# A change to a kernel

A Trainium2 kernel in raw Bass. Each change is traced through the code before it is run; then its result is given, and at the end why.

## The inputs

From the reference program:

~~~python
D_MODEL = 1024
BATCH = 1
SEQ = 256
DEPTH = 2
HEAD_DIM = 64
DIL_PATTERNS = ((128, 1), (512, 4), (2048, 16))
DIL_HEADS_PER_GROUP = 4
DIL_HEADS = len(DIL_PATTERNS) * DIL_HEADS_PER_GROUP
DIL_QBLOCK = 64
NA_HEADS = 8
GRID_W = 64
NA_ROWS_MAX = 8
NA_COLS = 16
NA_QCOLS = 16
D_FF = 2816
ROPE_THETA = 10000.0
RMS_EPS = 1e-6
NEG_INF = -1e30
DIL_QKV = 3 * DIL_HEADS * HEAD_DIM
NA_QKV = 3 * NA_HEADS * HEAD_DIM
IN_WIDTH = DIL_QKV + NA_QKV + 2 * D_MODEL
kernel_name = 'hybrid_dilated_neighbourhood_macaron'
_drawn_inputs = setup_inputs
def setup_inputs(seed: int = 0) -> dict:
    key = jax.random.key(seed)
    ks = jax.random.split(key, 14)
    f32 = jnp.float32
    def normal(k, shape, scale):
        return jax.random.normal(k, shape, f32) * scale
    def gain(k, shape):
        return 1.0 + 0.05 * jax.random.normal(k, shape, f32)
    return {
        'x': normal(ks[0], (BATCH, SEQ, D_MODEL), 1.0),
        'ffn1_norm': gain(ks[1], (DEPTH, D_MODEL)),
        'ffn1_w_up': normal(ks[2], (DEPTH, D_MODEL, 2 * D_FF), D_MODEL ** -0.5),
        'ffn1_w_down': normal(ks[3], (DEPTH, D_FF, D_MODEL), D_FF ** -0.5),
        'mix_norm': gain(ks[4], (DEPTH, D_MODEL)),
        'w_in': normal(ks[5], (DEPTH, D_MODEL, IN_WIDTH), D_MODEL ** -0.5),
        'na_rel_bias': normal(ks[6], (DEPTH, NA_HEADS, 2 * NA_ROWS_MAX - 1, 2 * NA_COLS - 1), 0.1),
        'w_branch_a': normal(ks[7], (DEPTH, DIL_HEADS_PER_GROUP * HEAD_DIM, D_MODEL), (DIL_HEADS_PER_GROUP * HEAD_DIM) ** -0.5),
        'w_branch_b': normal(ks[8], (DEPTH, NA_HEADS * HEAD_DIM, D_MODEL), (NA_HEADS * HEAD_DIM) ** -0.5),
        'w_out': normal(ks[9], (DEPTH, D_MODEL, D_MODEL), D_MODEL ** -0.5),
        'ffn2_norm': gain(ks[10], (DEPTH, D_MODEL)),
        'ffn2_w_up': normal(ks[11], (DEPTH, D_MODEL, 2 * D_FF), D_MODEL ** -0.5),
        'ffn2_w_down': normal(ks[12], (DEPTH, D_FF, D_MODEL), D_FF ** -0.5),
        'final_norm': gain(ks[13], (D_MODEL,)),
    }
def setup_inputs(seed=0):
    import zlib
    import numpy as np
    out = dict(_drawn_inputs(seed))
    spreads = {}
    factors = {'mix_norm': 3.63, 'na_rel_bias': 3.984}
    for name, (base, spread) in spreads.items():
        noise = np.random.default_rng([zlib.crc32(name.encode()), seed]).standard_normal(out[name].shape)
        drawn = base * np.exp(spread * noise) if base else spread * noise
        out[name] = jnp.asarray(drawn.astype(out[name].dtype))
    for name, factor in factors.items():
        out[name] = (out[name] * factor).astype(out[name].dtype)
    return out
~~~

## The kernel

This version passes the check below. Parts that the changes do not touch are left out, as marked.

~~~python
from contextlib import ExitStack
import concourse.bass as bass
import numpy as np
from concourse import mybir
ALU = mybir.AluOpType
ACT = mybir.ActivationFunctionType
F32 = mybir.dt.float32
F32R = mybir.dt.float32r
P = 128
SEQ = 256
TT = SEQ // P
D = 1024
KT = D // P
DEPTH = 2
D_FF = 2816
HD = 64
HALF = HD // 2
# ... lines 18 to 21 left out
NA_HEADS = 8
HEADS = DIL_HEADS + NA_HEADS
GRID_W = 64
NA_COLS = 16
REL_ROWS, REL_COLS = 15, 31
DIL_W = DIL_HEADS * HD
STRIDE = DIL_PATTERNS[1][1]
RUN = SEQ // STRIDE
# ... lines 30 to 35 left out
NB = 512
UNIT = 2048
RING = 3
FC = 256
CHUNKS = D_FF // FC
F_UNITS = 3 * CHUNKS
M_UNITS = 30
L_UNITS = 2 * F_UNITS + M_UNITS
F1_AT, M_AT, F2_AT = 0, F_UNITS, F_UNITS + M_UNITS
assert F_UNITS % RING == 0 and M_UNITS % RING == 0
PHASES = 3
# ... lines 47 to 49 left out
V_AT, VC_AT, NQ_AT, G_AT, BA_AT, BB_AT, O_AT = 6, 8, 9, 15, 23, 24, 26
# ... lines 51 to 57 left out
C_SIN = C_COS + TT * HALF
C_IDENT = C_SIN + TT * HALF
C_ALL = C_IDENT + P
# ... lines 61 to 78 left out
def build(nc, x_in, gains, w_up, w_down, w_in, rel_bias, w_a, w_b, w_out, consts, out):
    bias_rows = nc.dram_tensor("bias_rows", [DEPTH, P, NA_HEADS, BIAS_ROWS, GRID_W], F32, kind="Internal").ap()
    with ExitStack() as ctx:
        def sb(name, shape, dt=F32):
            return ctx.enter_context(nc.sbuf_tensor(name, shape, dt))
        def sem(name):
            return ctx.enter_context(nc.semaphore(name))
        raw = [sb(f"raw{i}", [P, UNIT]) for i in range(RING)]
        w_hi = [sb(f"w_hi{i}", [P, UNIT], F32R) for i in range(RING)]
# ... lines 88 to 93 stand in the diff
        kT = sb("kT", [P, PAIRS, SEQ])
        v = sb("v", [P, TT, HEADS * HD])
        qk_raw = sb("qk_raw", [P, TT, NB])
        gates = sb("gates", [P, TT, 2 * D])
        bias = sb("bias", [P, NA_HEADS, BIAS_ROWS, GRID_W])
        cst = sb("cst", [P, C_ALL])
        hT_hi = sb("hT_hi", [P, 2, SEQ], F32R)
        hT_lo = sb("hT_lo", [P, 2, SEQ], F32R)
# ... lines 102 to 115 left out
        wait_carrier = sb("wait_carrier", [P, 1])
        credits = sb("credits", [P, 2 * RING])
        flat_gates = gates[:, :, :].rearrange("p t n -> p (t n)")
        xg = flat_gates[:, 0:TT * D].rearrange("p (t n) -> p t n", t=TT)
# ... lines 120 to 130 left out
        na_mask = cst[:, C_NAMASK:C_COS]
        cos = cst[:, C_COS:C_SIN].rearrange("p (t d) -> p t d", t=TT)
        sin = cst[:, C_SIN:C_IDENT].rearrange("p (t d) -> p t d", t=TT)
        ident = cst[:, C_IDENT:C_ALL]
        mean_sq4, rstd, half_rstd, half_rstd2, minus_half, eps4 = (stat[:, i, :] for i in range(6))
# ... lines 136 to 142 stand in the diff
        SC = (6, 7)
        PT, OB = 2, 3
        YT = (6, 7, 2)
# ... lines 146 to 162 stand in the diff
        xg_ready = sem("xg_ready")
        xT_done = sem("xT_done")
        xT_hi = sem("xT_hi")
        xT_lo = sem("xT_lo")
        squares_done = sem("squares_done")
# ... lines 168 to 171 left out
        up_done = sem("up_done")
# ... lines 173 to 214 left out
        GROUP4 = ((0, 0), (1, 0), (0, 1), (1, 1))
        GROUP_END = ((0, 0), (0, 1), (1, 0), (1, 1))
        LAST = DEPTH * PHASES
        def groups(ph):
            return GROUP_END if ph == LAST else GROUP4
        def residues(rows):
            return rows.rearrange("(j r) d -> r j d", r=STRIDE)
        def stream_part(tile, r):
            at = r * RUN % P
            return tile[at:at + RUN, r * RUN // P, :]
        def yT_parts(yT, j):
            dst = yT[:, 2 * j:2 * j + 2, :]
            src = bank[YT[j]][:, :].rearrange("p (f s) -> p f s", f=2)
            if j == 0:
                return dst, src
            return dst.rearrange("p f (r j) -> p f r j", r=STRIDE), src.rearrange("p f (j r) -> p f r j", r=STRIDE)
        def keys(h):
            return P if GROUP_HEADS <= h < DIL_HEADS else SEQ
# ... lines 233 to 238 stand in the diff
            def unit(n, slot, parts):
# ... lines 240 to 247 stand in the diff
                    to = place[:, :].rearrange("p (k n) -> p k n", n=2 * FC)
                    for g in range(2):
                        cols = src[:, :, 4 * a:4 * a + 4, g * D_FF:(g + 1) * D_FF]
                        yield to[:, :, g * FC:(g + 1) * FC], cols[l, :, :, bass.ts(c, FC)]
                return parts
            def rows_unit(w, l, k0):
                src = w.rearrange("l (k p) n -> l p k n", p=P)
# ... lines 255 to 264 left out
            def cols_unit(l, c0, a):
                src = w_in.rearrange("l (k p) n -> l p k n", p=P)
                def parts(place):
                    to = place[:, :].rearrange("p (k n) -> p k n", n=NB)
# ... lines 269 to 272 left out
            def qk_unit(l, g, a):
                src = w_in.rearrange("l (k p) n -> l p k n", p=P)
                w = GROUP_HEADS * HD
                def parts(place):
                    to = place[:, :].rearrange("p (k n) -> p k n", n=NB)
                    for j in range(2):
                        c0 = j * DIL_W + g * w
                        yield to[:, :, j * w:(j + 1) * w], src[l, :, 4 * a:4 * a + 4, c0:c0 + w]
                return parts
            def last_v_unit(l):
                src = w_in.rearrange("l (k p) n -> l p k n", p=P)
                c0 = 2 * DIL_W + NB
                def parts(place):
                    to = place[:, :].rearrange("p (k n) -> p k n", n=DIL_W - NB)
# ... lines 287 to 306 stand in the diff
                n0 = l * L_UNITS + M_AT
                m = 0
                for g in range(GROUPS):
                    for a in range(2):
                        unit(n0 + m, m % RING, qk_unit(l, g, a))
                        m += 1
                for a in range(2):
                    unit(n0 + m, m % RING, cols_unit(l, 2 * DIL_W, a))
                    m += 1
                unit(n0 + m, m % RING, last_v_unit(l))
                m += 1
                for i in range(7):
                    for a in range(2):
                        unit(n0 + m, m % RING, cols_unit(l, NA_AT + i * NB, a))
# ... lines 321 to 334 stand in the diff
                sp.dma_start(residues(out)[r, :, :], stream_part(xg, r)).then_inc(out_written, 16)
            sp.wait_ge(out_written, 16 * STRIDE)
        @block.gpsimd
        def _(pool):
            for tile, number in ((minus_half, -0.5), (eps4, 4 * EPS)):
                pool.memset(tile, number).then_inc(numbers_set, 1)
            def norm_factors(ph):
# ... lines 342 to 350 left out
                pool.tensor_tensor(half_rstd2, rstd, half_rstd, ALU.mult).then_inc(rstd_ready, 1)
            pool.wait_ge(numbers_set, 2)
            norm_factors(0)
            for l in range(DEPTH):
                for a in range(2):
                    for r in range(BIAS_ROWS):
# ... lines 357 to 359 left out
                        pool.dma_start(dst, src).then_inc(bias_spread, 16)
            pool.wait_ge(consts_loaded, 16)
            for l in range(DEPTH):
# ... lines 363 to 371 left out
                pool.tensor_tensor(oh, oh, wts, ALU.mult).then_inc(mix_part, 1)
# ... lines 373 to 378 left out
                norm_factors(l * PHASES + 2)
                if l < DEPTH - 1:
                    norm_factors(l * PHASES + 3)
            for t in range(TT):
                pool.wait_ge(end_mean, t + 1)
# ... lines 384 to 395 stand in the diff
                turn = l * (L_UNITS // RING) + (at + u) // RING + 1
# ... lines 397 to 416 stand in the diff
                               scale=(1 if ph == LAST else 2) * D ** -0.5,
                               accum_out=half_sums[:, n, t:t + 1]).then_inc(squares_done, 1)
            def input_begin(ph):
                sum_squares(ph, 0)
                transposed_hi(ph, 0)
                sum_squares(ph, 1)
                sum_squares(ph, 2)
# ... lines 424 to 432 stand in the diff
            def feed_forward(l, f, at):
                ph = l * PHASES + 2 * f
                ff = l * 2 + f
                if ph > 0:
                    input_begin(ph)
                input_end(l, ph, at)
                def tanh(c):
                    for t in range(TT):
                        if t == 0:
                            act.wait_ge(up_done, ff * CHUNKS + c + 1)
                        else:
                            unit_used(act, l, at, *((1, None) if isinstance(c, int) and c == 0 else (0, c)))
                        act.activation(tanh_g[:, t, :], bank[UP[t]][:, 0:FC], ACT.Tanh,
                                       scale=half_rstd[:, t:t + 1]).then_inc(tanh_done, 1)
                def hT_upper(c):
                    for t in range(TT):
                        toks = slice(t * P, (t + 1) * P)
                        act.wait_ge(hT_done, ff * 2 * CHUNKS + c * 2 + t + 1)
                        act.activation(hT_hi[:, :, toks], bank[HT[t]][:, 0:2 * P].rearrange("p (k s) -> p k s", k=2),
                                       ACT.Copy).then_inc(hT_hi_done, 1)
                act.wait_ge(rstd_ready, ph + 1)
                tanh(0)
                with act.Fori(1, CHUNKS) as c:
                    hi(l, at, 0, c)
                    hi(l, at, 1, c)
                    hT_upper(c - 1)
                    hi(l, at, 2, c)
                    tanh(c)
                next_hi(l, f, at, 0)
                hT_upper(CHUNKS - 1)
                next_hi(l, f, at, 1)
            def mixer(l):
# ... lines 465 to 467 left out
                for m in range(M_UNITS):
# ... lines 469 to 507 left out
                    for j, i in enumerate(QK_CHUNKS):
                        if m == chunk_steps(i)[-1] + 2:
                            act.wait_ge(qkT_done, l * 5 + j + 1)
                            for s in range(2):
# ... lines 512 to 521 left out
                                act.activation(dst, ft, ACT.Copy, scale=HD ** -0.5 if is_q else 1.0).then_inc(qkT_read, 1)
# ... lines 523 to 525 left out
                    if m == Y_AT:
                        for j in range(3):
                            act.wait_ge(yT_done, l * 3 + j + 1)
                            dst, src = yT_parts(yT_hi, j)
                            act.activation(dst, src, ACT.Copy).then_inc(yT_hi_done, 1)
                    if m == O_AT - 1:
                        for g, (t, n) in enumerate(GROUP4):
                            act.wait_ge(mT_done, l * 4 + g + 1)
# ... lines 534 to 550 stand in the diff
                feed_forward(l, 1, F2_AT)
            for g in range(4):
                sum_squares(LAST, g)
            for t in range(TT):
                act.wait_ge(result_ready, t + 1)
                r = t * P // RUN + 1
                act.dma_start(residues(out)[r, :, :], stream_part(xg, r)).then_inc(out_written, 16)
            act.wait_ge(out_written, 16 * STRIDE)
        @block.vector
        def _(dve):
            for i in range(2 * RING):
                dve.memset(credits[:, i:i + 1], 0.0).then_inc((lo_done, split_free)[i % 2], 1)
            def lo(l, at, u, c=None):
                slot = (at + u) % RING
                n = l * L_UNITS + at + u
                if c is not None:
                    n = n + c * 3
                dve.wait_ge(hi_done, n + 1)
                dve.tensor_tensor(w_lo[slot][:, :], raw[slot][:, :], w_hi[slot][:, :].bitcast(F32),
# ... lines 570 to 620 stand in the diff
            def feed_forward(l, f, at):
                ph = l * PHASES + 2 * f
                ff = l * 2 + f
                if ph > 0:
                    input_groups(l, ph, at)
                input_end(l, ph, at)
                dve.wait_ge(rstd_ready, ph + 1)
                def hide(c):
                    for t in range(TT):
                        k = ff * 2 * CHUNKS + c * 2 + t + 1
                        dve.wait_ge(tanh_done, k)
                        dve.scalar_tensor_tensor(gated[:, t, :], tanh_g[:, t, :], 1.0, bank[UP[t]][:, 0:FC],
                                                 ALU.add, ALU.mult).then_inc(gated_done, 1)
                        dve.wait_ge(gated_done, k)
                        dve.scalar_tensor_tensor(hidden[:, t, :], gated[:, t, :], half_rstd2[:, t:t + 1],
                                                 bank[UP[t]][:, FC:2 * FC], ALU.mult, ALU.mult).then_inc(hidden_done, 1)
                def hT_lower(c):
                    for t in range(TT):
                        toks = slice(t * P, (t + 1) * P)
                        dve.wait_ge(hT_hi_done, ff * 2 * CHUNKS + c * 2 + t + 1)
                        dve.tensor_tensor(hT_lo[:, :, toks], bank[HT[t]][:, 0:2 * P].rearrange("p (k s) -> p k s", k=2),
                                          hT_hi[:, :, toks].bitcast(F32), ALU.subtract).then_inc(hT_lo_done, 1)
                hide(0)
                with dve.Fori(1, CHUNKS) as c:
                    lo(l, at, 0, c)
                    lo(l, at, 1, c)
                    hT_lower(c - 1)
                    lo(l, at, 2, c)
                    hide(c)
                next_lo(l, f, at)
                hT_lower(CHUNKS - 1)
# ... lines 652 to 744 left out
            def mixer(l):
# ... lines 746 to 749 left out
                for m in range(M_UNITS):
# ... lines 751 to 772 left out
                    if m == Y_AT:
                        for j in range(3):
                            dve.wait_ge(yT_hi_done, l * 3 + j + 1)
                            dst, src = yT_parts(yT_lo, j)
                            upper, _ = yT_parts(yT_hi, j)
                            dve.tensor_tensor(dst, src, upper.bitcast(F32), ALU.subtract).then_inc(yT_lo_done, 1)
                    if m == BA_AT:
                        dve.wait_ge(gates_done, l * 8 + 8)
                        for g, (t, n) in enumerate(GROUP4):
# ... lines 782 to 785 left out
                            dve.scalar_tensor_tensor(merged[:, t, n * NB:(n + 1) * NB], gates[:, t, n * NB:(n + 1) * NB], 1.0,
                                                     bank[BANK_A[t][n]][:, :], ALU.add, ALU.mult).then_inc(a_read, 1)
            def merged_lo(l, g):
                t, n = GROUP4[g]
                dve.wait_ge(mT_hi, l * 4 + g + 1)
                dve.tensor_tensor(a_lo[:, 4 * n:4 * n + 4, t * P:(t + 1) * P],
# ... lines 792 to 813 stand in the diff
                feed_forward(l, 1, F2_AT)
            end_groups(DEPTH - 1)
        @block.tensor
        def _(pe):
            def product(dst, s_hi, s_lo, m_hi, m_lo, start, stop):
# ... lines 819 to 821 left out
            def split_ready(l, at, u, c=None):
                n = l * L_UNITS + at + u
                if c is not None:
                    n = n + c * 3
                pe.wait_ge(lo_done, n + 1 + RING)
            def cols(slot, t, a, dst, start, stop, js=range(4), nk=4):
                w = UNIT // nk
                for j in js:
                    k = nk * a + j
                    mm = product(dst[:, 0:w], a_hi[:, k, t * P:(t + 1) * P], a_lo[:, k, t * P:(t + 1) * P],
                                 w_hi[slot][:, j * w:(j + 1) * w], w_lo[slot][:, j * w:(j + 1) * w],
                                 start and j == 0, stop and j == nk - 1)
                return mm
            def rows(slot, s_hi, s_lo, k0, t, n, dst, start, stop):
                for j in range(2):
                    at = j * D + n * NB
                    mm = product(dst[:, :], s_hi[:, k0 + j, t * P:(t + 1) * P], s_lo[:, k0 + j, t * P:(t + 1) * P],
                                 w_hi[slot][:, at:at + NB], w_lo[slot][:, at:at + NB], start and j == 0, stop and j == 1)
# ... lines 840 to 861 stand in the diff
                def up(c, a, t, slot):
                    mm = cols(slot, t, a, bank[UP[t]], a == 0, a == 1)
                    if t == 1:
                        mm.then_inc(split_free, 1)
                    elif a == 1:
                        mm.then_inc(up_done, 1)
                def turn(c, t):
                    pe.wait_ge(hidden_done, ff * 2 * CHUNKS + c * 2 + t + 1)
                    for j in range(2):
                        tr = pe.transpose(bank[HT[t]][:, j * P:(j + 1) * P], hidden[:, t, j * P:(j + 1) * P], ident)
                    tr.then_inc(hT_done, 1)
                def down(c, slot, start, stop, between=None):
                    for g, (t, n) in enumerate(groups(ph + 1) if stop else GROUP4):
                        if n == 0:
                            pe.wait_ge(hT_lo_done, ff * 2 * CHUNKS + c * 2 + t + 1)
                        if g == 3 and between is not None:
                            between()
                        mm = rows(slot, hT_hi, hT_lo, 0, t, n, bank[ACC[t][n]], start, stop)
                        if g == 3:
# ... lines 881 to 887 stand in the diff
                        pe.wait_ge(hidden_done, ff * 2 * CHUNKS + (c - 1) * 2 + t + 1)
                        up(c, 0, t, 2)
                    for t in range(TT):
                        turn(c - 1, t)
                    split_ready(l, at, 0, c)
                    for t in range(TT):
                        up(c, 1, t, 0)
                    split_ready(l, at, 1, c)
                    down(c - 1, 1, first, False, (lambda: turn(c, 0)) if last else None)
                chunk(1, True, False)
                with pe.Fori(2, CHUNKS - 1) as c:
                    chunk(c, False, False)
                chunk(CHUNKS - 1, False, True)
                turn(CHUNKS - 1, 1)
                split_ready(l, at, F_UNITS - 1)
                down(CHUNKS - 1, 2, False, True, lambda: next_transposes(l, f, ph + 1))
            def next_transposes(l, f, ph):
                if f == 0 or l < DEPTH - 1:
                    input_transposes(ph, 0)
            def qk_transposes(l, j, i):
                if i < GROUPS:
                    pe.wait_ge(rope_done, (l * GROUPS + i + 1) * 2)
                    src = qk_rot
                else:
                    pe.wait_ge(proj_read, l * 16 + 2 * i + 2)
                    src = qk_raw
                for f in range(4):
                    for t in range(TT):
                        at = (f % 2) * SEQ + t * P
                        tr = pe.transpose(bank[PROJ[i % 2][f // 2]][:, at:at + P], src[:, t, f * P:(f + 1) * P], ident)
                tr.then_inc(qkT_done, 1)
            def scores(l, p):
                for t in range(TT):
                    for hh in range(2):
# ... lines 922 to 924 left out
                        mm = pe.matmul(bank[SC[hh]][:, t * SEQ:t * SEQ + keys(h)], qT[rows_, p, t * P:(t + 1) * P],
                                       kT[rows_, p, k0:k0 + keys(h)], start=True, stop=True)
                        if t == TT - 1:
                            mm.then_inc(scores_done, 1)
            def turn_probs(l, h):
# ... lines 930 to 936 left out
                tr.then_inc(probsT_done, 1)
# ... lines 938 to 951 left out
            def mixer(l):
# ... lines 953 to 969 left out
                for m in range(2, O_AT):
# ... lines 971 to 990 left out
                    if i is not None:
# ... lines 992 to 1001 left out
                        for t in range(TT):
# ... lines 1003 to 1006 left out
                            for q in range(2):
                                js = range(q * nk // 2, (q + 1) * nk // 2)
                                mm = cols(slot, t, a, bank[PROJ[i % 2][t]], a == 0, last, js, nk)
                                if q == 1 and t == 1:
                                    mm.then_inc(split_free, 1)
                                elif q == 1 and last:
                                    mm.then_inc(proj_done, 1)
# ... lines 1014 to 1020 left out
                    elif m == BA_AT:
# ... lines 1022 to 1024 left out
                        for g, (t, n) in enumerate(GROUP4):
                            mm = rows(slot, yT_hi, yT_lo, 0, t, n, bank[BANK_A[t][n]], True, True)
                            mm.then_inc(a_done if g < 3 else split_free, 1)
                    else:
# ... lines 1029 to 1031 left out
                        last = m == BB_AT + 1
                        for g, (t, n) in enumerate(GROUP4):
                            if last and g == 3:
                                merged_transposes(0)
                            mm = rows(slot, yT_hi, yT_lo, 2 * (m - BB_AT) + 2, t, n, bank[BANK_B[t][n]], not last, last)
                            if g == 3:
                                mm.then_inc(split_free, 1)
                            elif last:
                                mm.then_inc(b_done, 1)
                merged_transposes(1)
                for j in range(4):
                    m = O_AT + j
                    split_ready(l, M_AT, m)
                    if j == 2:
                        pe.wait_ge(mT_lo, l * 4 + 4)
                    for g, (t, n) in enumerate(GROUP4):
                        if j == 0 and n == 0:
                            pe.wait_ge(mT_lo, l * 4 + t + 1)
                        if j == 3 and g == 3:
                            input_transposes(ph + 1, 0)
                        mm = rows((M_AT + m) % RING, a_hi, a_lo, 2 * j, t, n, bank[ACC[t][n]], j == 0, j == 3)
                        if g == 3:
                            mm.then_inc(split_free, 1)
                        elif j == 3:
                            mm.then_inc(acc_done, 1)
                    if j == 0:
# ... lines 1058 to 1063 stand in the diff
                mixer(l)
                feed_forward(l, 1, F2_AT)
_INS = ["ffn1_w_up", "ffn1_w_down", "ffn2_w_up", "ffn2_w_down", "w_in", "na_rel_bias", "w_branch_a", "w_branch_b", "w_out"]
def _constants():
    pos = np.arange(SEQ).reshape(RUN, STRIDE).T.reshape(-1)
    rel = pos[None, :] - pos[:, None]
    parts = []
    for g, (window, dilation) in enumerate(DIL_PATTERNS):
        half = window // 2 // dilation
# ... lines 1073 to 1087 left out
    parts.append(np.eye(P, dtype=np.float32))
# ... lines 1089 to 1104 left out
~~~

## The check

Each version is built for the chip and then run in the instruction-level simulator with its race detector on. The run must end, and the outputs must be finite and agree with the reference within bounds. A version can fail by a data race, a semaphore race, a deadlock, NaN or inf, wrong values, a read of memory that it has not written, or a refusal by the build. The simulator fills memory that was never written with NaN and refuses most reads of bytes that still belong to an earlier tile. The race detector takes semaphore waits and drains, with what follows from them, as order. Queue order serves between TensorE's matmuls and transposes, except in the row-tile case below; on another engine it does not order a compute instruction's write after an earlier compute instruction's read, whatever the distance. It also counts as data races, when nothing orders them, two engines on one PSUM bank and 32-partition quadrant, reads included; two matmuls from different row tiles of one tiling mode into one bank and quadrant; and two Pool instructions in which different Q7 cores both read or both write the same 16 partitions, the cores being counted from each operand's start partition. A wait on an engine's compute instruction covers its earlier compute instructions. Most reads of SBUF or PSUM bytes last written under another tensor's name are refused, padding included.

## Change 1, to the kernel above

~~~diff
--- before.py
+++ after.py
@@ -88,6 +88,8 @@
         w_lo = [sb(f"w_lo{i}", [P, UNIT], F32R) for i in range(RING)]
         x = sb("x", [P, TT, D])
         gain = sb("gain", [P, D])
+        gain_rows = sb("gain_rows", [P, P])
+        gainT = sb("gainT", [P, DEPTH * PHASES * KT])
         a_hi = sb("a_hi", [P, KT, SEQ], F32R)
         a_lo = sb("a_lo", [P, KT, SEQ], F32R)
         qT = sb("qT", [P, PAIRS, SEQ])
@@ -136,7 +138,7 @@
         half_sums = stat[:, 6:8, :]
         bank = [ctx.enter_context(nc.psum_tensor(f"bank{i}", [P, NB], F32)) for i in range(8)]
         UP = (0, 1)
-        TR = (2, 3)
+        TR = (2, 3, 4, 6)
         HT = (2, 3)
         ACC = ((4, 5), (6, 7))
         PROJ = ((0, 1), (4, 5))
@@ -146,17 +148,21 @@
         BANK_A = ((0, 1), (6, 7))
         BANK_B = ((4, 2), (5, 3))
         MT = (0, 1)
-        x_loaded = [sem(f"x_loaded{t}") for t in range(TT)]
+        x_loaded = [sem(f"x_loaded{g}") for g in range(4)]
         ident_loaded = sem("ident_loaded")
         consts_loaded = sem("consts_loaded")
-        first_gain = sem("first_gain")
         gain_loaded = sem("gain_loaded")
+        gain_rows_loaded = sem("gain_rows_loaded")
+        gain_turned = sem("gain_turned")
+        gainT_ready = sem("gainT_ready")
         bias_spread = sem("bias_spread")
         bias_loaded = sem("bias_loaded")
         bias_ready = sem("bias_ready")
         raw_arrived = [sem(f"raw_arrived{i}") for i in range(RING)]
         hi_done = sem("hi_done")
-        first_half = sem("first_half")
+        part_arrived = [sem(f"part_arrived{h}") for h in range(4)]
+        part_hi = sem("part_hi")
+        part_lo = sem("part_lo")
         lo_done = sem("lo_done")
         split_free = sem("split_free")
         x_updated = sem("x_updated")
@@ -233,6 +239,17 @@
         def unit_used(eng, l, at, u, c=None):
             n = l * L_UNITS + at + u + 1 + RING
             eng.wait_ge(split_free, n if c is None else n + c * 3)
+        def load_x(eng, g):
+            t, n = GROUP4[g]
+            runs = x[:, t, n * NB:(n + 1) * NB]
+            for i in range(P // RUN):
+                r = t * (P // RUN) + i
+                eng.dma_start(runs[i * RUN:(i + 1) * RUN, :], residues(x_in)[r, :, n * NB:(n + 1) * NB]).then_inc(x_loaded[g], 16)
+        def x_ready(eng, ph, g):
+            if ph == 0:
+                eng.wait_ge(x_loaded[g], 16 * P // RUN)
+            else:
+                eng.wait_ge(x_updated, (ph - 1) * 4 + g + 1)
         block = ctx.enter_context(nc.Block())
         @block.sync
         def _(sp):
@@ -240,8 +257,6 @@
                 sp.wait_ge(lo_done, n + 1)
                 for dst, src in parts(raw[slot]):
                     sp.dma_start(dst, src).then_inc(raw_arrived[slot], 16)
-            def load_gain(row):
-                sp.dma_start(gain[:, :], gains[row, :].partition_broadcast(P)).then_inc(gain_loaded, 16)
             def up_unit(f, l, c, a):
                 src = w_up[f].rearrange("l (k p) n -> l p k n", p=P)
                 def parts(place):
@@ -287,20 +302,32 @@
                     for j in range(2):
                         yield to[:, 4 * j:4 * j + 4, :], src[l, :, 4 * j:4 * j + 4, c0:NA_AT]
                 return parts
-            def feed_forward(f, l, at, next_gain):
+            def first_part(a, h):
+                src = w_up[0].rearrange("l (k p) n -> l p k n", p=P)
+                to = raw[a][:, :].rearrange("p (k n) -> p k n", n=2 * FC)
+                for g in range(2):
+                    k = 4 * a + 2 * h
+                    sp.dma_start(to[:, 2 * h:2 * h + 2, g * FC:(g + 1) * FC],
+                                 src[0, :, k:k + 2, g * D_FF:g * D_FF + FC]).then_inc(part_arrived[2 * a + h], 16)
+            def feed_forward(f, l, at):
                 n0 = l * L_UNITS + at
-                unit(n0, 0, up_unit(f, l, 0, 0))
-                unit(n0 + 1, 1, up_unit(f, l, 0, 1))
+                if n0 > 0:
+                    unit(n0, 0, up_unit(f, l, 0, 0))
+                    unit(n0 + 1, 1, up_unit(f, l, 0, 1))
                 with sp.Fori(1, CHUNKS) as c:
                     unit(n0 + c * 3 - 1, 2, up_unit(f, l, c, 0))
                     unit(n0 + c * 3, 0, up_unit(f, l, c, 1))
                     unit(n0 + c * 3 + 1, 1, down_unit(f, l, c - 1))
-                load_gain(next_gain)
                 unit(n0 + F_UNITS - 1, 2, down_unit(f, l, CHUNKS - 1))
-            sp.dma_start(gain[:, 0:NB], gains[0, 0:NB].partition_broadcast(P)).then_inc(first_gain, 16)
-            sp.dma_start(ident, consts[:, C_IDENT:C_ALL]).then_inc(ident_loaded, 16)
+            load_x(sp, 0)
+            first_part(0, 0)
+            load_x(sp, 2)
+            first_part(0, 1)
+            load_x(sp, 3)
+            first_part(1, 0)
+            first_part(1, 1)
             for l in range(DEPTH):
-                feed_forward(0, l, F1_AT, l * PHASES + 1)
+                feed_forward(0, l, F1_AT)
                 sp.wait_ge(bias_spread, 16 * DEPTH * 2 * BIAS_ROWS)
                 sp.dma_start(bias[:, :, :, :].rearrange("p h r k -> p (h r k)"),
                              bias_rows.rearrange("l p h r k -> l p (h r k)")[l, :, :]).then_inc(bias_loaded, 16)
@@ -321,14 +348,15 @@
                         m += 1
                 unit(n0 + m, m % RING, rows_unit(w_a, l, 0))
                 m += 1
-                load_gain(l * PHASES + 2)
+                if l == DEPTH - 1:
+                    sp.dma_start(gain[:, :], gains[LAST, :].partition_broadcast(P)).then_inc(gain_loaded, 16)
                 for k0 in (0, 2):
                     unit(n0 + m, m % RING, rows_unit(w_b, l, k0))
                     m += 1
                 for k0 in range(0, KT, 2):
                     unit(n0 + m, m % RING, rows_unit(w_out, l, k0))
                     m += 1
-                feed_forward(1, l, F2_AT, l * PHASES + 3)
+                feed_forward(1, l, F2_AT)
             for t in range(TT):
                 sp.wait_ge(result_ready, t + 1)
                 r = t * P // RUN
@@ -384,12 +412,10 @@
                 pool.tensor_tensor(rstd[:, t:t + 1], mean_sq4[:, t:t + 1], minus_half[:, t:t + 1], ALU.pow).then_inc(rstd_ready, 1)
         @block.scalar
         def _(act):
-            def load_x(t):
-                for r in range(t * P // RUN, (t + 1) * P // RUN):
-                    act.dma_start(stream_part(x, r), residues(x_in)[r, :, :]).then_inc(x_loaded[t], 16)
-            for t in range(TT):
-                load_x(t)
-            act.dma_start(gain[:, NB:D], gains[0, NB:D].partition_broadcast(P)).then_inc(gain_loaded, 16)
+            act.dma_start(ident, consts[:, C_IDENT:C_ALL]).then_inc(ident_loaded, 16)
+            act.dma_start(gain_rows[0:DEPTH * PHASES * KT, :],
+                          gains[0:LAST, :].rearrange("g (k p) -> (g k) p", p=P)).then_inc(gain_rows_loaded, 16)
+            load_x(act, 1)
             def hi(l, at, u, c=None):
                 slot = (at + u) % RING
                 n = l * L_UNITS + at + u
@@ -397,20 +423,19 @@
                 if c is not None:
                     n = n + c * 3
                     turn = turn + c
-                act.wait_ge(raw_arrived[slot], turn * 32)
+                act.wait_ge(raw_arrived[slot], (turn if slot == 2 else turn - 1) * 32)
                 act.wait_ge(split_free, n + 1)
                 act.activation(w_hi[slot][:, :], raw[slot][:, :], ACT.Copy).then_inc(hi_done, 1)
             def transposed_hi(ph, g):
                 t, n = GROUP4[g]
                 act.wait_ge(xT_done, ph * 4 + g + 1)
-                act.activation(a_hi[:, 4 * n:4 * n + 4, t * P:(t + 1) * P],
-                               bank[TR[g % 2]][:, :].rearrange("p (k s) -> p k s", k=4), ACT.Copy).then_inc(xT_hi, 1)
+                for j in range(4):
+                    k = 4 * n + j
+                    act.activation(a_hi[:, k, t * P:(t + 1) * P], bank[TR[g]][:, j * P:(j + 1) * P], ACT.Copy,
+                                   scale=gainT[:, ph * KT + k:ph * KT + k + 1]).then_inc(xT_hi, 1)
             def sum_squares(ph, g):
                 t, n = groups(ph)[g]
-                if ph == LAST:
-                    act.wait_ge(x_updated, (ph - 1) * 4 + g + 1)
-                else:
-                    act.wait_ge(xg_ready, ph * 4 + g + 1)
+                x_ready(act, ph, g)
                 if g >= 2:
                     act.wait_ge(squares_done, ph * 4 + g - 1)
                 act.activation(squares[:, g % 2 * NB:(g % 2 + 1) * NB], x[:, t, n * NB:(n + 1) * NB], ACT.Square,
@@ -424,9 +449,10 @@
                 transposed_hi(ph, 1)
             def input_end(l, ph, at):
                 hi(l, at, 2)
-                sum_squares(ph, 3)
-                transposed_hi(ph, 2)
-                transposed_hi(ph, 3)
+                if ph > 0:
+                    sum_squares(ph, 3)
+                    transposed_hi(ph, 2)
+                    transposed_hi(ph, 3)
             def next_hi(l, f, at, u):
                 if f == 0 or l < DEPTH - 1:
                     hi(l, at, F_UNITS + u)
@@ -534,17 +560,22 @@
                             act.activation(a_hi[:, 4 * n:4 * n + 4, t * P:(t + 1) * P],
                                            bank[MT[g % 2]][:, :].rearrange("p (k s) -> p k s", k=4),
                                            ACT.Copy).then_inc(mT_hi, 1)
+            def first_hi(a, h):
+                act.wait_ge(part_arrived[2 * a + h], 32)
+                half = act.activation(w_hi[a][:, h * D:(h + 1) * D], raw[a][:, h * D:(h + 1) * D], ACT.Copy)
+                half.then_inc(part_hi if h == 0 else hi_done, 1)
+            act.wait_ge(gainT_ready, 1)
             transposed_hi(0, 0)
-            act.wait_ge(raw_arrived[0], 32)
-            act.activation(w_hi[0][:, 0:D], raw[0][:, 0:D], ACT.Copy).then_inc(first_half, 1)
-            act.activation(w_hi[0][:, D:UNIT], raw[0][:, D:UNIT], ACT.Copy).then_inc(hi_done, 1)
+            first_hi(0, 0)
             transposed_hi(0, 1)
+            first_hi(0, 1)
+            transposed_hi(0, 2)
+            transposed_hi(0, 3)
+            first_hi(1, 0)
+            first_hi(1, 1)
+            for g in range(4):
+                sum_squares(0, g)
             act.dma_start(cst[:, 0:C_IDENT], consts[:, 0:C_IDENT]).then_inc(consts_loaded, 16)
-            hi(0, F1_AT, 1)
-            for t in range(TT):
-                act.wait_ge(x_loaded[t], 16 * P // RUN)
-                sum_squares(0, t)
-            sum_squares(0, 2)
             for l in range(DEPTH):
                 feed_forward(l, 0, F1_AT)
                 mixer(l)
@@ -570,51 +601,52 @@
                                   ALU.subtract).then_inc(lo_done, 1)
             def update(l, ph, end, g):
                 t, n = groups(ph)[g]
-                k = (ph - 1) * 4 + g + 1
                 if g < 3:
                     dve.wait_ge(acc_done, (ph - 1) * 3 + g + 1)
                 else:
                     unit_used(dve, l, end, -1)
                 part = x[:, t, n * NB:(n + 1) * NB]
                 dve.scalar_tensor_tensor(part, bank[ACC[t][n]][:, :], 0.5, part, ALU.mult, ALU.add).then_inc(x_updated, 1)
-                return k
-            def scaled(ph, g, updated=None):
-                t, n = groups(ph)[g]
-                if updated is not None:
-                    dve.wait_ge(x_updated, updated)
+            def scaled(g):
+                t, n = groups(LAST)[g]
+                dve.wait_ge(x_updated, (LAST - 1) * 4 + g + 1)
                 dve.tensor_tensor(xg[:, t, n * NB:(n + 1) * NB], x[:, t, n * NB:(n + 1) * NB],
                                   gain[:, n * NB:(n + 1) * NB], ALU.mult).then_inc(xg_ready, 1)
             def transposed_lo(ph, g):
                 t, n = GROUP4[g]
-                dve.wait_ge(xT_hi, ph * 4 + g + 1)
-                dve.tensor_tensor(a_lo[:, 4 * n:4 * n + 4, t * P:(t + 1) * P],
-                                  bank[TR[g % 2]][:, :].rearrange("p (k s) -> p k s", k=4),
-                                  a_hi[:, 4 * n:4 * n + 4, t * P:(t + 1) * P].bitcast(F32),
-                                  ALU.subtract).then_inc(xT_lo, 1)
+                for j in range(4):
+                    k = 4 * n + j
+                    dve.wait_ge(xT_hi, (ph * 4 + g) * 4 + j + 1)
+                    dve.scalar_tensor_tensor(a_lo[:, k, t * P:(t + 1) * P], bank[TR[g]][:, j * P:(j + 1) * P],
+                                             gainT[:, ph * KT + k:ph * KT + k + 1],
+                                             a_hi[:, k, t * P:(t + 1) * P].bitcast(F32),
+                                             ALU.mult, ALU.subtract).then_inc(xT_lo, 1)
             def input_groups(l, ph, at):
-                dve.wait_ge(gain_loaded, ph * 16 + 16)
                 for g in range(3):
-                    scaled(ph, g, update(l, ph, at, g))
+                    update(l, ph, at, g)
                 transposed_lo(ph, 0)
-                scaled(ph, 3, update(l, ph, at, 3))
+                update(l, ph, at, 3)
                 transposed_lo(ph, 1)
                 lo(l, at, 1)
             def end_groups(l):
-                dve.wait_ge(gain_loaded, LAST * 16 + 16)
+                dve.wait_ge(gain_loaded, 16)
                 for t in range(TT):
                     for n in range(2):
                         g = 2 * t + n
-                        scaled(LAST, g, update(l, LAST, L_UNITS, g))
+                        update(l, LAST, L_UNITS, g)
+                        scaled(g)
                     dve.wait_ge(squares_done, LAST * 4 + 2 * t + 2)
                     dve.scalar_tensor_tensor(mean_sq4[:, t:t + 1], half_sums[:, 0, t:t + 1], EPS, half_sums[:, 1, t:t + 1],
                                              ALU.add, ALU.add).then_inc(end_mean, 1)
                     dve.wait_ge(rstd_ready, LAST + t + 1)
-                    dve.wait_ge(xg_ready, LAST * 4 + 2 * t + 2)
+                    dve.wait_ge(xg_ready, 2 * t + 2)
                     dve.tensor_scalar(xg[:, t, :], xg[:, t, :], rstd[:, t:t + 1], None, ALU.mult).then_inc(result_ready, 1)
             def input_end(l, ph, at):
-                transposed_lo(ph, 2)
+                if ph > 0:
+                    transposed_lo(ph, 2)
                 lo(l, at, 2)
-                transposed_lo(ph, 3)
+                if ph > 0:
+                    transposed_lo(ph, 3)
             def next_lo(l, f, at):
                 if f == 0 or l < DEPTH - 1:
                     lo(l, at, F_UNITS)
@@ -792,22 +824,25 @@
                                   bank[MT[g % 2]][:, :].rearrange("p (k s) -> p k s", k=4),
                                   a_hi[:, 4 * n:4 * n + 4, t * P:(t + 1) * P].bitcast(F32),
                                   ALU.subtract).then_inc(mT_lo, 1)
-            dve.wait_ge(first_gain, 16)
-            dve.wait_ge(x_loaded[0], 16 * P // RUN)
-            scaled(0, 0)
+            def first_lo(a, h):
+                part = slice(h * D, (h + 1) * D)
+                if h == 0:
+                    dve.wait_ge(part_hi, a + 1)
+                else:
+                    dve.wait_ge(hi_done, a + 1)
+                half = dve.tensor_tensor(w_lo[a][:, part], raw[a][:, part], w_hi[a][:, part].bitcast(F32), ALU.subtract)
+                half.then_inc(part_lo if h == 0 else lo_done, 1)
+            dve.wait_ge(gain_turned, 1)
+            dve.tensor_copy(gainT[:, :], bank[5][:, 0:LAST * KT]).then_inc(gainT_ready, 1)
+            dve.wait_ge(gainT_ready, 1)
             transposed_lo(0, 0)
-            dve.wait_ge(x_loaded[1], 16 * P // RUN)
-            scaled(0, 1)
-            dve.wait_ge(first_half, 1)
-            dve.tensor_tensor(w_lo[0][:, 0:D], raw[0][:, 0:D], w_hi[0][:, 0:D].bitcast(F32), ALU.subtract)
-            dve.wait_ge(hi_done, 1)
-            dve.tensor_tensor(w_lo[0][:, D:UNIT], raw[0][:, D:UNIT], w_hi[0][:, D:UNIT].bitcast(F32),
-                              ALU.subtract).then_inc(lo_done, 1)
+            first_lo(0, 0)
             transposed_lo(0, 1)
-            dve.wait_ge(gain_loaded, 16)
-            scaled(0, 2)
-            scaled(0, 3)
-            lo(0, F1_AT, 1)
+            first_lo(0, 1)
+            transposed_lo(0, 2)
+            transposed_lo(0, 3)
+            first_lo(1, 0)
+            first_lo(1, 1)
             for l in range(DEPTH):
                 feed_forward(l, 0, F1_AT)
                 mixer(l)
@@ -840,22 +875,39 @@
                 return mm
             def input_transposes(ph, g):
                 t, n = GROUP4[g]
-                pe.wait_ge(xg_ready, ph * 4 + g + 1)
-                if g >= 2:
-                    pe.wait_ge(xT_lo, ph * 4 + g - 1)
+                x_ready(pe, ph, g)
                 for j in range(4):
                     c = n * NB + j * P
-                    tr = pe.transpose(bank[TR[g % 2]][:, j * P:(j + 1) * P], xg[:, t, c:c + P], ident)
+                    tr = pe.transpose(bank[TR[g]][:, j * P:(j + 1) * P], x[:, t, c:c + P], ident)
                 tr.then_inc(xT_done, 1)
             def input_products(l, ph, at, part):
                 input_transposes(ph, 1)
                 for a in range(2):
                     split_ready(l, at, a)
                     for t in range(TT):
-                        pe.wait_ge(xT_lo, ph * 4 + 2 * a + t + 1)
+                        pe.wait_ge(xT_lo, (ph * 4 + 2 * a + t + 1) * 4)
                         part(a, t)
                         if a == 0:
                             input_transposes(ph, t + 2)
+            def first_products():
+                input_transposes(0, 1)
+                for a in range(2):
+                    for h in range(2):
+                        if h == 0:
+                            pe.wait_ge(part_lo, a + 1)
+                        else:
+                            split_ready(0, F1_AT, a)
+                        for t in range(TT):
+                            pe.wait_ge(xT_lo, (2 * a + t) * 4 + 2 * h + 2)
+                            mm = cols(a, t, a, bank[UP[t]], a == 0, a == 1, (2 * h, 2 * h + 1))
+                            if h == 1:
+                                if t == 1:
+                                    mm.then_inc(split_free, 1)
+                                elif a == 1:
+                                    mm.then_inc(up_done, 1)
+                        if a == 0 and h == 0:
+                            input_transposes(0, 2)
+                            input_transposes(0, 3)
             def feed_forward(l, f, at):
                 ph = l * PHASES + 2 * f
                 ff = l * 2 + f
@@ -881,7 +933,10 @@
                             mm.then_inc(split_free, 1)
                         elif stop:
                             mm.then_inc(acc_done, 1)
-                input_products(l, ph, at, lambda a, t: up(0, a, t, a))
+                if ph == 0:
+                    first_products()
+                else:
+                    input_products(l, ph, at, lambda a, t: up(0, a, t, a))
                 def chunk(c, first, last):
                     split_ready(l, at, -1, c)
                     for t in range(TT):
@@ -1058,6 +1113,8 @@
                         merged_transposes(2)
                         merged_transposes(3)
             pe.wait_ge(ident_loaded, 16)
+            pe.wait_ge(gain_rows_loaded, 16)
+            pe.transpose(bank[5][:, 0:LAST * KT], gain_rows[0:LAST * KT, :], ident[0:LAST * KT, 0:LAST * KT]).then_inc(gain_turned, 1)
             input_transposes(0, 0)
             for l in range(DEPTH):
                 feed_forward(l, 0, F1_AT)
~~~

### Trace

1. The hunks, in order.
- SBUF gains `gain_rows` [128,128] and `gainT` [128,48].
- `TR` becomes banks (2,3,4,6).
- `x_loaded` gets four entries. New: `gain_rows_loaded`, `gain_turned`, `gainT_ready`, `part_arrived[0..3]`, `part_hi`, `part_lo`.
- Helpers `load_x`, `x_ready`.
- SP: `load_gain` goes, `first_part` fills `raw[0]`, `raw[1]` in halves, `gain` is loaded once from row `LAST`.
- ACT: loads `ident`, `gain_rows`, x group 1; `hi` waits one turn less on slots 0 and 1; `transposed_hi` becomes four scaled copies; `sum_squares` uses `x_ready`; `first_hi`.
- DVE: `scaled` only at the end; `transposed_lo` in four parts; `input_groups` loses its waits; `first_lo`; copy of `bank[5]` to `gainT`.
- PE: transposes `x` directly into `bank[TR[g]]`; `first_products`; gain transpose into `bank[5]`.

2. Semaphore counts.
- `load_x` issues P // RUN = 128 // 64 = 2 DMAs per group, total 32; `16 * P // RUN` = 32.
- `first_part` issues 2 DMAs on its own semaphore; `first_hi` waits for 32.
- Units 0 and 1 no longer raise `raw_arrived`. Unit 3 (slot 0): `turn` = 0 + 1 + c = 2, wait 32, its first arrival. Unit 2 (slot 2): turn 1, wait 32. These match.
- `hi_done` reaches 1 at `first_hi(0,1)` and 2 at `first_hi(1,1)`, as `first_lo` expects with `a + 1`.
- `lo_done` is 3 from the credits, then 4 and 5; `split_ready` waits n + 1 + 3 = 4, 5. SP's `unit(3)` waits 4, after both halves of `raw[0]` were read.
- `xT_hi` and `xT_lo` rise 16 per phase; `(ph * 4 + 2 * a + t + 1) * 4` gives 4, 8, 12, 16 in phase 0.
- `xg_ready` now rises only in `scaled`: 2 after t = 0, 4 after t = 1, as waited.

3. Gain path. `gains[0:LAST]` is 6 × 8 = 48 rows of 128, written to `gain_rows[0:48]`, and only those rows are read. The transpose writes `bank[5][:, 0:48]` after both load waits; DVE copies after `gain_turned`; ACT and DVE wait `gainT_ready`. Column `ph * KT + k` holds gain[ph, k·128 + p], the right per-partition scalar for a transposed block. Later PE writes to bank 5 follow `xT_lo` waits on DVE instructions behind that copy. This chain holds.

4. Banks 4 and 6 as `TR[2]`, `TR[3]` in phases above 0. They are `ACC[0][0]` and `ACC[1][0]`, read by `update` g = 0 and g = 1. `input_transposes(ph, 2)` waits `x_updated` ≥ (ph−1)·4 + 3, which covers updates 0 to 2; group 3 waits for all four. The next accumulation there, `down(0, ...)`, comes after `xT_lo` ≥ (ph·4+4)·4. Closed by `x_ready(pe, ph, g)`. The removed wait `xT_lo` for g ≥ 2 guarded reuse of banks 2 and 3, which groups 2 and 3 no longer use.

5. ACT and DVE on `bank[TR[g]]`. Group g = 0, phase 0, bank 2, all 128 partitions.
- PE: four transposes, then `xT_done` = 1.
- ACT: `act.wait_ge(xT_done, 1)`, then four activations with no wait between them, reading columns 0:128, 128:256, 256:384, 384:512 and raising `xT_hi` to 1, 2, 3, 4.
- DVE: for j = 0, `dve.wait_ge(xT_hi, (ph * 4 + g) * 4 + j + 1)` is a wait for 1, then it reads `bank[2][:, 0:128]`. For j = 1 it waits for 2, for j = 2 for 3.
- Is DVE's j = 0 read ordered against ACT's j = 1, 2, 3 reads? The wait for 1 covers ACT's j = 0 and earlier instructions only. In the other direction, ACT's j = 1 waits on nothing from DVE; its last DVE wait is `gainT_ready`, raised before `transposed_lo(0, 0)`.
- Before the change, one ACT copy read the whole bank and DVE waited for it.
- The Trainium skill, page "PSUM — Partial Sum Buffer", states that two different engines on one bank and quadrant collide, a ScalarE read with a VectorE read included, even on disjoint columns. The check counts the same pair.
- Only DVE's j = 3 (wait for 4) is behind all ACT reads. DVE j = 0, 1, 2 are unordered with ACT's later reads of bank 2: a PSUM bank conflict, present whatever the schedule, in the first group of phase 0 and in every later group.

6. Deadlock before that point? PE: gain transpose, `input_transposes(0,0)`, `(0,1)`, then `part_lo` ≥ 1 and `xT_lo` ≥ 2 (t = 0), ≥ 6 (t = 1). ACT needs `xT_done` 2 for `transposed_hi(0,1)`, given by PE before those waits. `transposed_hi(0,2)` needs `xT_done` 3, issued after a = 0, h = 0, which depends only on group 1. `split_ready(0, F1_AT, 0)` needs `first_lo(0,1)`, ahead of `transposed_lo(0,2)` on DVE. No cycle arises.

7. `first_products` indices. a = 0, h = 0 uses k = 0, 1 of group t, needing `xT_lo` ≥ 4t + 2; a = 1, h = 1, t = 1 needs 16. `start` falls on a = 0, j = 0 and `stop` on a = 1, j = 3. `first_part` fills k-slots 2h, 2h+1, columns h·1024 to (h+1)·1024, the slice `first_hi` copies.

8. Operands. An activation Copy takes a pointer `scale`; the Trainium skill does not say that Copy refuses one, and the builder's rule is not printed. `scalar_tensor_tensor` has one PSUM tensor, an SBUF tensor and an SBUF scalar, both from partition 0. New SBUF is 512 + 192 bytes per partition; the total cannot be formed from the printed lines.

9. Removed waits. In `input_groups`, the wait on `x_updated` inside `scaled` is gone; later DVE updates write the same parts a phase later, behind waits on PE semaphores, and PE itself waited on `x_updated`. Whether `update` in phase 1 is ordered after ACT's `sum_squares(0, g)` read: `dve.wait_ge(rstd_ready, ph + 1)` follows the norm factors, whose waits are left out. The `gain` load now has a single writer and `end_groups` waits for 16. The mixer's input lines are left out.

10. Weighing. Counts, indices and the new bank choice close on printed lines. The conflict of step 5 rests on printed waits alone, holds on every schedule, and is reached at the first `transposed_lo(0, 0)`, ahead of the open items in step 9. A build refusal of the scaled Copy would come earlier but nothing printed supports it. The forecast is a data race on bank 2 between ACT's later copies and DVE's first subtraction.

Verdict before the run: it fails with a data race (chance of passing: 4 in 100).

### Result

The version failed with a data race.

~~~text
PsumBankConflict: PSUM bank conflict (core 0): DVE READ(bank2) and the earlier Activation READ(bank2) both use PSUM bank 2, partitions 0-31, and nothing orders them: the earlier instruction is Activation instruction #8 and engine DVE is only synchronized with Activation instructions through #5.
Prior Instruction I-635 : ACT Activation out=[dt.float32r@a_hi_set+768:[[2048, 128], [1, 128]]] in=[dt.float32@bank2_set+384:[[512, 128], [1, 128]], 0, dt.float32@gainT_set+3:[[48, 128], [1, 1]], 0] func=ActivationFunctionType.Copy  update:S[xT_hi]++1
Current Instruction I-1585 : DVE TensorScalarPtr wait:S[xT_hi]>=1 out=[dt.float32r@a_lo_set:[[2048, 128], [1, 128]]] in=[dt.float32@bank2_set:[[512, 128], [1, 128]], dt.float32@gainT_set:[[48, 128], [1, 1]], dt.float32@a_hi_set:[[2048, 128], [1, 128]]] op0=AluOpType.mult reverse0=False op1=AluOpType.subtract reverse1=False apply_transpose=False is_tensor_scalar_addr=False is_scalar_tensor_tensor=True is_tensor_tensor_scan=False negate_second_output=False  update:S[xT_lo]++1
~~~

## Trying a fix

Step 5 found it. The current DVE read carries `xT_hi` >= 1, so DVE knows Activation through #5, the j = 0 copy; the earlier #8 is the j = 3 copy, at column 384 of bank 2. DVE must wait for all four.

~~~diff
--- before.py
+++ after.py
@@ -615,7 +615,7 @@
             def transposed_lo(ph, g):
                 t, n = GROUP4[g]
+                dve.wait_ge(xT_hi, (ph * 4 + g + 1) * 4)
                 for j in range(4):
                     k = 4 * n + j
-                    dve.wait_ge(xT_hi, (ph * 4 + g) * 4 + j + 1)
                     dve.scalar_tensor_tensor(a_lo[:, k, t * P:(t + 1) * P], bank[TR[g]][:, j * P:(j + 1) * P],
                                              gainT[:, ph * KT + k:ph * KT + k + 1],
~~~

The wait for `(ph * 4 + g + 1) * 4` puts every DVE read of a group's bank behind its four copies. ACT needs nothing from DVE between those copies, so no cycle arises, and `xT_lo` counts stay. Later groups use other banks; PE rewrites follow `xT_lo` waits. What remains is a fault hidden behind this one, likely in left-out mixer lines that relied on the removed `scaled` waits; the printed chains close. Chance of passing: 83 in 100.

The patched version passed the check.

The run confirms the cause: with the wait for all four copies before a group's first subtraction, the check passes, though the patched version was not run on a chip. This cures the fault. It gives up the overlap of ACT and DVE inside one group, which a shared bank cannot allow; the four copies, their scales from `gainT` and the partial `xT_lo` waits stay. A single `xT_hi` increment on ACT's fourth copy would also serve, with the counts changed.

## Why change 1 failed

The deciding rule comes from the Trainium skill, "PSUM — Partial Sum Buffer": two engines on one bank and quadrant collide, reads and disjoint columns included. Before the change, the single copy's increment meant ScalarE had finished with the bank. A chip would be harmed where the reads overlap: the same page reports status 1004 and wrong data for colliding readers.

The trace in hindsight. Step 5 decided it and holds.

The values in step 2, "gives 4, 8, 12, 16 in phase 0", are right for the formula, but phase 0 runs `first_products`, so that wait first runs at ph = 1, with 20, 24, 28, 32 (likely, as the mixer's call is left out). Step 6 is false in "depends only on group 1": it also needs group 0 (`xT_lo` ≥ 2) and `part_lo` ≥ 1.

Step 4 is false in "The next accumulation there, `down(0, ...)`" for the mixer's phases, where `PROJ` uses bank 4 and `SC` uses bank 6 before any `down`.

Steps 8 and 9 left points open for want of printed lines. The build accepted the scaled Copy and the SBUF total, and the patched version's run showed no second fault.

To carry over. When one engine's access to a PSUM bank is split into column pieces, check that each access by another engine to the same bank and quadrant, reads included, is ordered against every piece, not only against the piece whose columns it touches.
